# A change to a kernel

A Trainium2 kernel in raw Bass. Each change is traced through the code before it is run; then its result is given, and at the end why.

## The inputs

From the reference program:

~~~python
D_MODEL = 1024
BATCH = 1
SEQ = 1024
DEPTH = 1
DEC_BATCH = 8
DEC_SEQ = 4
PAST_LEN = 8192
PAGE_SIZE = 128
HEAD_DIM = 64
N_HEADS = 8
D_ATTN = N_HEADS * HEAD_DIM
D_CONV = D_MODEL - D_ATTN
CONV_WIDTH = 3
WINDOWS = (128, 512, 2048)
DILATIONS = (1, 4, 16)
MAX_WINDOW = max(WINDOWS)
Q_BLOCK = 128
D_IN = 3 * D_ATTN + 3 * D_CONV
D_FF = -(-8 * D_MODEL // (3 * 256)) * 256
RMS_EPS = 1e-6
ATTN_SCALE = HEAD_DIM ** -0.5
NEG_INF = -1e30
kernel_name = "hymba_longnet_shortconv_step"
_drawn_inputs = setup_inputs
def setup_inputs(seed: int = 0) -> dict:
    key = jax.random.key(seed)
    ks = jax.random.split(key, 16)
    f32 = jnp.float32
    n_buf = min(MAX_WINDOW, PAST_LEN)
    def nrm(k, shape, scale):
        return jax.random.normal(k, shape, f32) * scale
    return {
        'x_prompt': nrm(ks[0], (BATCH, SEQ, D_MODEL), 1.0),
        'x_sample': nrm(ks[1], (DEC_BATCH, DEC_SEQ, D_MODEL), 1.0),
        'state_attn_k': nrm(ks[2], (DEPTH, DEC_BATCH, n_buf, N_HEADS, HEAD_DIM), 1.0),
        'state_attn_v': nrm(ks[3], (DEPTH, DEC_BATCH, n_buf, N_HEADS, HEAD_DIM), 1.0),
        'state_conv': nrm(ks[4], (DEPTH, DEC_BATCH, CONV_WIDTH - 1, D_CONV), 1.0),
        'norm_mix_g': 1.0 + nrm(ks[5], (DEPTH, D_MODEL), 0.01),
        'w_in': nrm(ks[6], (DEPTH, D_MODEL, D_IN), D_MODEL ** -0.5),
        'w_conv': nrm(ks[7], (DEPTH, CONV_WIDTH, D_CONV), CONV_WIDTH ** -0.5),
        'w_out': nrm(ks[8], (DEPTH, D_ATTN + D_CONV, D_MODEL), (D_ATTN + D_CONV) ** -0.5),
        'norm_ffn_g': 1.0 + nrm(ks[9], (DEPTH, D_MODEL), 0.01),
        'w_gate': nrm(ks[10], (DEPTH, D_MODEL, D_FF), D_MODEL ** -0.5),
        'w_up': nrm(ks[11], (DEPTH, D_MODEL, D_FF), D_MODEL ** -0.5),
        'w_down': nrm(ks[12], (DEPTH, D_FF, D_MODEL), D_FF ** -0.5),
        'norm_final_g': 1.0 + nrm(ks[13], (D_MODEL,), 0.01),
    }
def setup_inputs(seed=0):
    import zlib
    import numpy as np
    out = dict(_drawn_inputs(seed))
    spreads = {}
    factors = {'norm_mix_g': 3.827,
     'norm_ffn_g': 39.864,
     'norm_final_g': 30.028,
     'state_attn_k': 2.942,
     'state_attn_v': 3.572}
    for name, (base, spread) in spreads.items():
        noise = np.random.default_rng([zlib.crc32(name.encode()), seed]).standard_normal(out[name].shape)
        drawn = base * np.exp(spread * noise) if base else spread * noise
        out[name] = __import__('jax').numpy.asarray(drawn.astype(out[name].dtype))
    for name, factor in factors.items():
        out[name] = (out[name] * factor).astype(out[name].dtype)
    return out
~~~

## The kernel

This version passes the check below. Parts that the changes do not touch are left out, as marked.

~~~python
from contextlib import ExitStack
import numpy as np
import concourse.bass as bass
from concourse import mybir
F32 = mybir.dt.float32
F32R = mybir.dt.float32r
I32 = mybir.dt.int32
I16 = mybir.dt.int16
ALU = mybir.AluOpType
ACT = mybir.ActivationFunctionType
AX = mybir.AxisListType
P = 128
D = 1024
KT = D // P
PROMPT = 1024
NB, NT = 8, 4
SAMP = NB * NT
TOK = PROMPT + SAMP
NC = 3
CH = TOK // NC
HEADS, HD = 8, 64
DA = HEADS * HD
PAST = 2048
FF = 2816
GROUPS = FF // (2 * P)
EPS = 1e-6
LN2, LN3 = float(np.log(2.0)), float(np.log(3.0))
MASKED = -1e30
SLOPE = [2.0 ** -(h + 1) for h in range(HEADS)]
QK_UNITS, V_UNITS, CONV_UNITS, OUT_UNITS, FFN_UNITS = 8, 4, 12, 8, 6 * GROUPS
UNITS = QK_UNITS + V_UNITS + CONV_UNITS + OUT_UNITS + FFN_UNITS
CONV0 = QK_UNITS + V_UNITS
OUT0 = CONV0 + CONV_UNITS
FFN0 = OUT0 + OUT_UNITS
RING = 3
STAGE = 2
PROWS = 4
QK_JOBS = QK_UNITS * NC
VT = PROMPT // P + 1
V_JOBS = 2 * VT
CONV_JOBS = CONV_UNITS * NC
IN_JOBS = QK_JOBS + V_JOBS + CONV_JOBS
def f32(ap):
    return ap.bitcast(F32)
def build(nc, xT, w, gains, taps, conv_state, state_k, state_v, yT, kT, v_out, conv_tail):
    with ExitStack() as ctx:
        def sb(name, shape, dt=F32):
            return ctx.enter_context(nc.sbuf_tensor(name, shape, dt))
        def sem(name):
            return ctx.enter_context(nc.semaphore(name))
        act_hi = sb("act_hi", [P, KT, TOK], F32R)
        act_lo = sb("act_lo", [P, KT, TOK], F32R)
        pair_hi = sb("pair_hi", [P, 4, TOK], F32R)
        pair_lo = sb("pair_lo", [P, 4, TOK], F32R)
        w_stage = sb("w_stage", [P, STAGE, 1024])
        w_hi = sb("w_hi", [P, RING, 1024], F32R)
# ... lines 57 to 96 left out
        last_hi, last_lo = (t[:, 0:4, :].rearrange("p k t -> p (k t)") for t in (pt_hi, pt_lo))
        silu = work[:, 2112:2112 + 2 * TOK].rearrange("p (f t) -> p f t", f=2)
        q_rows = work[0:SAMP, 3168:3168 + DA]
        h_c = acc_c = work[:, 0:TOK]
# ... lines 101 to 132 left out
        ps = ctx.enter_context(nc.psum_tensor("ps", [P, 8, 512], F32))
        qk_d = nc.dram_tensor("qk_d", [8, P, 2, TOK], F32).ap()
        v_d = nc.dram_tensor("v_d", [HEADS, P, KT, P], F32).ap()
        q_rows_d = nc.dram_tensor("q_rows_d", [SAMP, DA], F32).ap()
# ... lines 137 to 160 left out
        exped, pt_hi_done, low_done, mix_hi = sem("exped"), sem("pt_hi_done"), sem("low_done"), sem("mix_hi")
        h_sq, silu_done, hid_hi = sem("h_sq"), sem("silu_done"), sem("hid_hi")
        dve_chain = sem("dve_chain")
        mean_sq, y_done, lo_done = sem("mean_sq"), sem("y_done"), sem("lo_done")
# ... lines 165 to 171 left out
        h_done, h_ss = sem("h_done"), sem("h_ss")
        hidden, hid_lo, added = sem("hidden"), sem("hid_lo"), sem("added")
        block = ctx.enter_context(nc.Block())
        def norm_slot(which, i):
            return sq6[i % 6] if which == 0 else out32[:, 2 + i % 2, :]
        def cols(c):
            return slice(CH * c, CH * (c + 1))
        @block.sync
        def _(sp):
            def unit(u, slot=None):
                if slot is not None or u >= STAGE:
                    sp.wait_ge(w_split, 2 * (u - STAGE) + 2)
                s = u % STAGE if slot is None else slot
                sp.dma_start(w_stage[:, s, :], w[u]).then_inc(w_in[s], 16)
            unit(0)
# ... lines 187 to 193 left out
            def load_queries(n):
                b, which = divmod(n, 3)
                if which == 1:
                    sp.dma_start(qc, q_rows_d.rearrange("(b t) n -> b t n", b=NB)[b].unsqueeze(1)
                                 .broadcast_to([NT, 32, DA])).then_inc(ld_qc, 16)
                elif which == 2:
                    sp.dma_start(qn, q_rows_d.rearrange("(b t) n -> b (t n)", b=NB)[b].unsqueeze(0)
                                 .broadcast_to([P, NT * DA])).then_inc(ld_qn, 16)
            def load_keys(n):
                b, which = divmod(n, 3)
                if n >= 3:
                    sp.wait_ge(key_used, n + 1)
# ... lines 206 to 258 left out
            for p in range(4):
                for n in range(4):
                    if p < 3 and KEYS_EARLY + 4 * p + n + 3 < 3 * NB:
                        load_keys(KEYS_EARLY + 4 * p + n + 3)
                        load_queries(KEYS_EARLY + 4 * p + n + 3)
                    if n < 3 and 16 + 3 * p + n < OUT0 + 1 + STAGE:
                        unit(16 + 3 * p + n)
            sp.wait_ge(key_sum, 3 * NB)
# ... lines 267 to 276 left out
            def load_head(hh, tile):
                r = slice(HD * hh, HD * hh + HD)
                s = st_in[hh]
                for half in range(2):
                    d = slice(HD * half, HD * half + HD)
                    sp.dma_start(f32(st_q[hh][d]), qk_d[tile, r, half, 0:PROMPT]).then_inc(s, 16)
                    sp.dma_start(f32(st_khi[hh][d]), qk_d[4 + tile, r, 0, 0:PROMPT]).then_inc(s, 16)
                    sp.dma_start(f32(st_klo[hh][d]), qk_d[4 + tile, r, 1, 0:PROMPT]).then_inc(s, 16)
                sp.dma_start(f32(st_v[hh]), v_d[2 * tile + hh]).then_inc(s, 16)
# ... lines 286 to 303 left out
            for i in range(NC * KT):
                c, k = divmod(i, KT)
                sp.wait_ge(y_done, 2 * NC * KT + i + 1)
                sp.dma_start(yT[:, k, cols(c)], res[:, k, cols(c)]).then_inc(y_out, 16)
# ... lines 308 to 313 left out
        def _(pool):
# ... lines 315 to 317 left out
            chain(pool.affine_select(out=ident[:, :], in_=ident[:, :], compare_op=ALU.not_equal, fill=1.0,
                                     base=0, pattern=[[-1, P]], channel_multiplier=1))
            def split(u, slot, stage, arrived, released, hi=None, lo=None):
                pool.wait_ge(w_in[stage], arrived)
                if released is not None:
                    pool.wait_ge(job_done, released)
                    pool.tensor_tensor(gate_cell[:, 0:1], ones[:, 0:1], ones[:, 0:1], ALU.mult)
                hi, lo = (w_hi[:, slot, :], w_lo[:, slot, :]) if hi is None else (hi, lo)
                pool.tensor_copy(hi, w_stage[:, stage, :]).then_inc(w_split, 1)
                pool.wait_ge(w_split, 2 * u + 1)
                pool.tensor_tensor(lo, w_stage[:, stage, :], f32(hi), ALU.subtract).then_inc(w_split, 1)
            def straight(u):
                if u in (CONV0 - 1, UNITS - 1):
                    split(u, None, u % STAGE, 16 * (u // STAGE + 1), None, last_hi, last_lo)
                    return
                split(u, u % RING, u % STAGE, 16 * (u // STAGE + 1), jobs_through(u - RING) if u >= RING else None)
            straight(0)
            chain(pool.iota(age_i[:, :], pattern=[[-1, 1024]], base=896, channel_multiplier=1))
            for t in range(NT):
                q = slice(32 * t, 32 * t + 32)
                chain(pool.iota(age_cls_i[q, 0:3], pattern=[[-16, 3]], base=2048, channel_multiplier=-48))
                chain(pool.iota(age_cls_i[q, 3:6], pattern=[[-4, 3]], base=512, channel_multiplier=-12))
            chain(pool.iota(age_near_i[:, :], pattern=[[1, NT]], base=128, channel_multiplier=-1))
            chain(pool.iota(age_self_i[:, :, :], pattern=[[1, NT], [4, NB]], base=0, channel_multiplier=-1))
            chain(pool.affine_select(out=age_self_i[:, :, :], in_=age_self_i[:, :, :], compare_op=ALU.is_ge,
                                     fill=-1.0, base=0, pattern=[[0, NT], [-4, NB]], channel_multiplier=1))
            chain(pool.affine_select(out=age_self_i[:, :, :], in_=age_self_i[:, :, :], compare_op=ALU.is_ge,
                                     fill=-1.0, base=3, pattern=[[0, NT], [4, NB]], channel_multiplier=-1))
            chain(pool.memset(head_mask[:, :, :], 0.0))
            for t in range(NT):
                chain(pool.affine_select(out=head_mask[:, :, :], in_=head_mask[:, :, :],
                                         compare_op=ALU.not_equal, fill=1.0, base=-8 * t,
                                         pattern=[[-1, HEADS], [0, HD]], channel_multiplier=1))
            chain(pool.memset(sel_t[:, :], 1.0))
            chain(pool.affine_select(out=sel_t[:, :], in_=sel_t[:, :], compare_op=ALU.is_ge, fill=0.0,
                                     base=0, pattern=[[-8, NT]], channel_multiplier=1))
            pool.affine_select(out=sel_t[:, :], in_=sel_t[:, :], compare_op=ALU.is_ge, fill=0.0,
                               base=7, pattern=[[8, NT]], channel_multiplier=-1).then_inc(made, 1)
            straight(1)
            straight(2)
            for i in range(1, NC * KT, 2):
                c, k = divmod(i, KT)
                pool.wait_ge(hi_done, i + 1)
                pool.tensor_tensor(act_lo[:, k, cols(c)], norm_slot(0, i), f32(act_hi[:, k, cols(c)]),
                                   ALU.subtract).then_inc(pool_lo, 1)
            for u in range(3, OUT0 + 1):
                straight(u)
            def normalise(it, s):
                it, back, s = lagged(it, s)
                n = P * (s % KT + 1)
                if s % KT >= POOL_TILE:
                    pool.wait_ge(rec_done, 16 * it + s + 1 - 16 * back)
                    pool.tensor_tensor(prow[s % PROWS][:, 0:n], prow[s % PROWS][:, 0:n],
                                       row_rec[:, s % 4:s % 4 + 1].broadcast_to([P, n]),
                                       ALU.mult).then_inc(pool_normed, 1)
            def tick(it, s, first=False, last=False):
                if in_range(s - 1, first, last):
                    normalise(it, s - 1)
            for s in range(16):
                tick(0, s, first=True)
            with pool.Fori(1, 4) as it:
                for s in range(16):
                    tick(it, s)
            tick(4, 0, last=True)
            pool.wait_ge(pv_done, 4 * HEADS)
            for u in range(OUT0 + 1, FFN0 + 16):
                straight(u)
            with pool.Fori(0, 4) as it:
                for s in range(12):
                    u = FFN0 + 16 + s
                    split(12 * it + u, u % RING, u % STAGE, 96 * it + 16 * (u // STAGE + 1),
                          72 * it + jobs_through(u - RING))
            straight(UNITS - 2)
            straight(UNITS - 1)
            for j, (n, c) in enumerate(LAST_ORDER):
                pool.wait_ge(h_sq, NC * KT + j + 1)
                if n == 0:
                    pool.tensor_copy(ssum[:, cols(c)], sq6[j % 6]).then_inc(last_ss, 1)
                else:
                    pool.wait_ge(last_ss, j)
                    pool.tensor_tensor(ssum[:, cols(c)], ssum[:, cols(c)], sq6[j % 6], ALU.add).then_inc(last_ss, 1)
        @block.tensor
        def _(pe):
            def unit_ready(u):
                pe.wait_ge(w_split, 2 * u + 2)
            def three_pass(out, unit_slot, k, wcols, rhs_hi, rhs_lo, first, last):
                hi, lo = w_hi[:, unit_slot, wcols], w_lo[:, unit_slot, wcols]
                pe.matmul(out, hi, rhs_hi, start=first, stop=False)
                pe.matmul(out, hi, rhs_lo, start=False, stop=False)
                return pe.matmul(out, lo, rhs_hi, start=False, stop=last)
            def tile_job(bank, c, slot):
                for k in range(KT):
                    mm = three_pass(ps[:, bank, 0:CH], slot, k, slice(P * k, P * k + P),
                                    act_hi[:, k, cols(c)], act_lo[:, k, cols(c)], k == 0, k == KT - 1)
                mm.then_inc(job_done, 1)
            pe.wait_ge(made, 1)
            for k in range(KT):
                pe.wait_ge(sq_done, k + 1)
                for c in range(NC):
                    mm = pe.matmul(ps[:, c, 0:CH], ones[:, :], sq[k % 2][:, cols(c)], start=(k == 0), stop=(k == KT - 1))
                mm.then_inc(ss_done, 1)
            pe.wait_ge(mean_sq, NC)
            for j, (n, c) in enumerate(QK_ORDER):
                unit_ready(n)
                if n == 0:
                    pe.wait_ge(lo_done, KT // 2 * (c + 1))
                    pe.wait_ge(pool_lo, KT // 2 * (c + 1))
                if j >= 6:
                    pe.wait_ge(job_copied, j - 5)
                tile_job(j % 6, c, n % RING)
                if j == Q_ROWS_JOB:
                    pe.wait_ge(new_kept, 4)
                    for m in range(4):
                        mm = pe.transpose(ps[0:SAMP, 6, P * m:P * m + P], q_s[:, m, :], ident[:, :])
                    mm.then_inc(q_turned, 1)
            pe.wait_ge(new_kept, 8)
            for odd in range(2):
                if odd:
                    pe.wait_ge(self_scores, 1)
# ... lines 437 to 473 left out
            for p in range(4):
                for kind in range(3):
                    n = 3 * p + kind
                    unit_ready(CONV0 + n)
                    for c in range(NC):
                        j = QK_JOBS + V_JOBS + NC * n + c
                        pe.wait_ge(job_copied, j - (2 if n % 3 == 0 else 5))
                        tile_job(3 * (kind % 2) + c, c, n % RING)
                        if p == 3 and NC * kind + c in MAXIMA_BEHIND:
                            new_maxima(MAXIMA_BEHIND.index(NC * kind + c))
            pe.wait_ge(job_copied, IN_JOBS)
            def to_channels(b):
                pe.wait_ge(ob_done, b + 1)
                for n in range(4):
                    mm = pe.matmul(ps[:, 0, 32 * n + 4 * b:32 * n + 4 * b + 4], o_b[:, P * n:P * n + P],
                                   sel_t[:, :], start=True, stop=True)
                mm.then_inc(new_turned, 1)
# ... lines 491 to 514 left out
            def scores(it, s):
                it, back, s = lagged(it, s)
                hh, i = divmod(s, KT)
                if i == 0:
                    pe.wait_ge(st_in[hh], 112 * it + 112 * (1 - back))
                if not (is_first(it, back) and s < 2):
                    pe.wait_ge(biased, 16 * it + s - 1 - 16 * back)
                q = st_q[hh][:, P * i:P * i + P]
                for half, width in score_blocks(i):
                    kc = slice(512 * half, 512 * half + width)
                    out = ps[:, 2 * (s % 2) + half, 0:width]
                    pe.matmul(out, q, st_khi[hh][:, kc], start=True, stop=False)
                    mm = pe.matmul(out, q, st_klo[hh][:, kc], start=False, stop=True)
                mm.then_inc(scored, 1)
            def turn(it, s):
# ... lines 530 to 532 left out
                for f, (fs, bank, k0, nk) in enumerate(FILLS):
                    if fs != s:
                        continue
                    if not (is_first(it, back) and f < 3):
                        pe.wait_ge(pt_lo_done, 24 * it + f - 2 - 24 * back)
                    for k in range(nk):
# ... lines 539 to 541 left out
            def values(it, s):
                it, back, s = lagged(it, s)
                u = s // 2
                hh, i = divmod(s, KT)
                pe.wait_ge(pt_lo_done, 24 * it + fills_through(s) - 24 * back)
                if not (is_first(it, back) and u == 0):
                    pe.wait_ge(o_sum, 8 * it + u - 8 * back)
                for k in range(i + 1):
# ... lines 550 to 554 left out
            def tick(it, s, first=False, last=False):
                if (s - VALUES_LAG) % 2 == 1 and in_range(s - VALUES_LAG, first, last):
                    values(it, s - VALUES_LAG)
                if in_range(s - TURN_LAG, first, last):
                    turn(it, s - TURN_LAG)
                if not last:
                    scores(it, s)
# ... lines 562 to 572 left out
            def sum_of_squares(which, c):
                pe.wait_ge((h_ss, last_ss)[which], chunk_end(which, c))
                if which == 0 and c == 2:
                    pe.wait_ge(mean_sq, NC + 1)
                bank = 6 + c % 2 if which == 0 else c
                pe.matmul(ps[:, bank, 0:CH], ones[:, :], ssum[:, cols(c)], start=True, stop=True).then_inc(ss_all, 1)
            for j, (n, c) in enumerate(OUT_ORDER):
# ... lines 580 to 582 left out
                for k in range(KT):
                    hi, lo = (act_hi, act_lo) if k < 4 else (pair_hi, pair_lo)
                    mm = three_pass(ps[:, j % 6, 0:CH], (OUT0 + n) % RING, k, slice(P * k, P * k + P),
                                    hi[:, k % 4, cols(c)], lo[:, k % 4, cols(c)], k == 0, k == KT - 1)
# ... lines 587 to 589 left out
            def gate_up(it, g, first=False):
                if first:
                    for i, (n, c) in enumerate(FIRST_GATES):
                        if n == 0:
                            pe.wait_ge(lo_done, LOWS + KT * (c + 1))
                        unit_ready(FFN0 + n)
                        tile_job(3 * n + c, c, (FFN0 + n) % RING)
                        if i == 0:
                            sum_of_squares(0, 2)
                for n in range(2 if first else 0, 4):
                    u = FFN0 + n if first else FFN0 + 6 * g - 2 + n
                    unit_ready(12 * it + u)
                    for c in range(NC):
# ... lines 603 to 608 left out
            def down(it, g, last=False):
                u0 = UNITS - 2 if last else FFN0 + 6 * (g + 1) + 2
                unit_ready(u0 + 1 if last else 12 * it + u0 + 1)
                pe.wait_ge(hid_lo, 12 * it + 6 * g + 6)
                if last:
                    pe.wait_ge(added, NC * KT * (GROUPS - 1))
                else:
                    pe.wait_ge(hidden, 12 * it + 6 * (g + 1) + 1)
                for i in range(NC * KT):
                    n, c = LAST_ORDER[i] if last else divmod(i, NC)
                    if i >= 2:
                        if last:
# ... lines 621 to 623 left out
                    for f in range(2):
                        hi, lo = (last_hi, last_lo) if last and f else (w_hi[:, (u0 + f) % RING], w_lo[:, (u0 + f) % RING])
                        hi, lo = hi[:, P * n:P * n + P], lo[:, P * n:P * n + P]
                        out = ps[:, 6 + i % 2, 0:CH]
                        x_hi, x_lo = (t[:, 2 * (g % 2) + f, cols(c)] for t in (pair_hi, pair_lo))
                        pe.matmul(out, hi, x_hi, start=(f == 0), stop=False)
                        pe.matmul(out, hi, x_lo, start=False, stop=False)
                        mm = pe.matmul(out, lo, x_hi, start=False, stop=(f == 1))
                    mm.then_inc(job_done, 1)
                    if last and i in LAST_SUMS_BEHIND:
                        sum_of_squares(1, LAST_SUMS_BEHIND.index(i))
                if last:
# ... lines 636 to 643 left out
        def _(act):
            def copy(out, in_):
                return act.activation(out, in_, ACT.Copy)
            def take_root(which, c):
                act.wait_ge(mean_sq, NC * which + c + 1)
                act.activation(rstd[:, cols(c)], rstd[:, cols(c)], ACT.Sqrt).then_inc(root, 1)
            def normal_hi(which, c):
                for k in range(KT):
                    i = KT * c + k
                    act.wait_ge(y_done, NC * KT * which + i + 1)
                    copy(act_hi[:, k, cols(c)], norm_slot(which, i)).then_inc(hi_done, 1)
# ... lines 655 to 698 left out
            def exponentials(it, s):
                act.wait_ge(biased, 16 * it + s + 1)
                n = P * (s % KT + 1)
                act.activation(prow[s % PROWS][:, 0:n], prow[s % PROWS][:, 0:n], ACT.Exp, scale=-1.0,
                               bias=row_neg[:, s % 4:s % 4 + 1],
                               accum_out=row_sum[:, s % 4:s % 4 + 1]).then_inc(exped, 1)
            def high(it, s):
                it, back, s = lagged(it, s)
                u = s // 2
                for f, (fs, bank, k0, nk) in enumerate(FILLS):
                    if fs != s:
                        continue
                    act.wait_ge(turned, 24 * it + f + 1 - 24 * back)
                    if not (is_first(it, back) and u < 2):
                        act.wait_ge(pv_done, 8 * it + u - 1 - 8 * back)
                    copy(pts_hi[u % 2][:, k0:k0 + nk, P * (s % 2):P * (s % 2) + P],
                         ps[:, bank, 0:P * nk].rearrange("p (k t) -> p k t", k=nk)).then_inc(pt_hi_done, 1)
            def lower_half(it, s):
                it, back, s = lagged(it, s)
                u = s // 2
                act.wait_ge(pv_done, 8 * it + u + 1 - 8 * back)
                if not (is_first(it, back) and u < 2):
                    act.wait_ge(o_sum, 8 * it + u - 1 - 8 * back)
                copy(o_low[u % 2], ps[HD:P, 7, 0:256]).then_inc(low_done, 1)
            def outputs(it, s):
                it, back, s = lagged(it, s)
                u = s // 2
                r = slice(HD * (u // 4), HD * (u // 4) + HD)
                act.wait_ge(o_sum, 8 * it + u + 1 - 8 * back)
                copy(act_hi[r, it - back, 256 * (u % 4):256 * (u % 4) + 256], o32[u % 2][r]).then_inc(mix_hi, 1)
            def tick(it, s, first=False, last=False):
                if not last:
                    exponentials(it, s)
                if (s - HALF_LAG) % 2 == 1 and in_range(s - HALF_LAG, first, last):
                    lower_half(it, s - HALF_LAG)
                if in_range(s - HIGH_LAG, first, last):
                    high(it, s - HIGH_LAG)
                if (s - MIX_LAG) % 2 == 1 and in_range(s - MIX_LAG, first, last):
                    outputs(it, s - MIX_LAG)
# ... lines 738 to 744 left out
            def square(which, j):
                n, c = H_ORDERS[which][j]
                act.wait_ge(h_done, NC * KT * which + j + 1)
                if j >= 6:
                    act.wait_ge((h_ss, last_ss)[which], j - 5)
                act.activation(sq6[j % 6], res[:, n, cols(c)], ACT.Square).then_inc(h_sq, 1)
# ... lines 751 to 757 left out
            def gates(it, g, first=False):
                job = OUT_JOB0 + 24 if first else 72 * it + FFN_JOB0 + 36 * g
                for i in range(6):
                    f, c = FIRST_GATES[i] if first else divmod(i, NC)
                    act.wait_ge(job_done, job + i + 1)
                    if not first:
                        act.wait_ge(hid_lo, 12 * it + 6 * (g - 1) + i + 1)
                    act.activation(silu[:, f, cols(c)], ps[:, 3 * f + c, 0:CH], ACT.Silu).then_inc(silu_done, 1)
                for i in range(6):
                    f, c = divmod(i, NC)
                    act.wait_ge(hidden, 12 * it + 6 * g + i + 1)
                    if not first:
                        act.wait_ge(job_done, job)
                    copy(pair_hi[:, 2 * (g % 2) + f, cols(c)], silu[:, f, cols(c)]).then_inc(hid_hi, 1)
            gates(0, 0, first=True)
            with act.Fori(0, 5) as it:
# ... lines 774 to 781 left out
        def _(dve):
            chain = Chain(dve, dve_chain)
            def count_steps(out, age, age_i, n_i, a, b, scale):
                yield chain(dve.tensor_copy(age, age_i))
                yield chain(dve.tensor_scalar(n_i, age_i, 3, None, ALU.bitwise_and))
                yield chain(dve.tensor_scalar(b, n_i, 0.0, None, ALU.is_equal))
                yield chain(dve.scalar_tensor_tensor(a, age, 512.0, b, ALU.is_le, ALU.mult))
                yield chain(dve.scalar_tensor_tensor(a, age, 128.0, a, ALU.is_le, ALU.add))
                yield chain(dve.tensor_scalar(n_i, age_i, 15, None, ALU.bitwise_and))
                yield chain(dve.tensor_scalar(b, n_i, 0.0, None, ALU.is_equal))
                yield chain(dve.scalar_tensor_tensor(b, age, 2048.0, b, ALU.is_le, ALU.mult))
                yield chain(dve.tensor_tensor(a, a, b, ALU.add))
# ... lines 794 to 799 left out
            def count_log(*args):
                for _ in count_steps(*args):
                    pass
            def mean_square(which, c):
                if which == 0:
                    dve.wait_ge(ss_done, KT)
                else:
                    dve.wait_ge(ss_all, NC * (which - 1) + c + 1)
                bank = 6 + c % 2 if which == 1 else c
                dve.tensor_scalar(rstd[:, cols(c)], ps[:, bank, 0:CH], 1.0 / D, EPS, ALU.mult, ALU.add).then_inc(mean_sq, 1)
            def normal(which, c, k, dst):
                if k == 0:
                    dve.wait_ge(root, NC * which + c + 1)
                    chain(dve.reciprocal(rstd[:, cols(c)], rstd[:, cols(c)]))
                dve.scalar_tensor_tensor(dst, res[:, k, cols(c)], g_sb[:, which, k:k + 1], rstd[:, cols(c)],
                                         ALU.mult, ALU.mult).then_inc(y_done, 1)
            def norm(which, c):
                def low(i):
                    k = i % KT
                    if which == 0 and k % 2:
                        return
                    dve.wait_ge(hi_done, NC * KT * which + i + 1)
                    dve.tensor_tensor(act_lo[:, k, cols(c)], norm_slot(which, i), f32(act_hi[:, k, cols(c)]),
                                      ALU.subtract).then_inc(lo_done, 1)
                for k in range(KT):
                    i = KT * c + k
                    if which == 0 and i >= 6:
                        dve.wait_ge((lo_done, pool_lo)[k % 2], i // 2 - 2)
                    elif which and i >= 2:
                        dve.wait_ge(lo_done, LOWS + i - 1)
                    normal(which, c, k, norm_slot(which, i))
                    if k >= 1:
                        low(i - 1)
                low(KT * c + KT - 1)
            dve.wait_ge(consts_in, 48)
            for c in range(NC):
# ... lines 836 to 839 left out
            def low_part(j, hi, lo, src, wait):
                dve.wait_ge(part_hi, wait)
                dve.tensor_tensor(lo, src, f32(hi), ALU.subtract).then_inc(part_lo, 1)
            def keys(n):
                b, which = divmod(n, 3)
                if which < 2:
                    k_blk, ld = ((k_far, ld_far), (k_mid, ld_mid))[which]
# ... lines 847 to 866 left out
            for j in range(QK_JOBS + V_JOBS):
                dve.wait_ge(job_copied, j + 1)
                src, hl = out32[:, j % 2, :], out_hl[:, j % 2, :]
                if j < QK_JOBS:
                    n, c = QK_ORDER[j]
                    if c == NC - 1:
                        keep, scale = (q_s, HD ** -0.5) if n < 4 else (k_s, 1.0)
                        dve.tensor_scalar(keep[:, n % 4, :], src[:, CH - SAMP:CH], scale, None,
                                          ALU.mult).then_inc(new_kept, 1)
                    hi, lo = hl[:, 0:CH], hl[:, CH:2 * CH]
                else:
                    vb, tt = divmod(j - QK_JOBS, VT)
                    src = src[:, 0:256].rearrange("p (h d) -> p h d", h=4)
                    parts = hl[:, 0:512].rearrange("p (h s d) -> p h s d", h=4, s=2)
                    hi, lo = parts[:, :, 0, :], parts[:, :, 1, :]
                if j >= QK_JOBS and tt == VT - 1:
                    dve.tensor_copy(v_s[:, 256 * vb:256 * vb + 256],
                                    out32[0:SAMP, j % 2, 0:256]).then_inc(part_lo, 1)
# ... lines 885 to 899 left out
            def new_tokens_shift():
# ... lines 901 to 907 left out
                for s, age, cnt, n in ((s_cls, age_cls, cnt_cls, P), (s_near, age_near, cnt_near, P),
                                       (s_self, age_self, cnt_self, SAMP)):
                    a3 = age[:, :].unsqueeze(2) if s is not s_self else age[:, :].rearrange("p (t b) -> p t b", t=NT)
                    c3 = cnt[:, :].unsqueeze(2) if s is not s_self else cnt[:, :].rearrange("p (t b) -> p t b", t=NT)
                    for h in range(HEADS):
                        view = s[:, :, :, h]
# ... lines 914 to 930 left out
                own = s_self[:, :, :, :].rearrange("p t b h -> p (t b h)")
                chain(dve.tensor_tensor(near, near, ps[:, 6, 0:256], ALU.subtract))
                chain(dve.tensor_tensor(own, own, ps[0:SAMP, 6, 0:256], ALU.subtract))
                for t in range(NT):
                    q = slice(32 * t, 32 * t + 32)
                    v = s_cls[q, :, :, :].rearrange("p j b h -> p j (b h)")
                    ins = dve.tensor_tensor(v, v, ps[q, 6, 64 * t:64 * t + 64].unsqueeze(1).broadcast_to([32, 6, 64]),
                                            ALU.subtract)
                    if t < NT - 1:
                        chain(ins)
                ins.then_inc(shifted, 1)
            for p in range(4):
# ... lines 943 to 953 left out
                for k in range(3):
                    w_k = taps_sb[:, p, k:k + 1]
                    for acc, u in ((acc_c[:, 0:PROMPT], u_c[:, k:k + PROMPT]), (acc_s, u_s[:, :, k:k + NT])):
                        if k == 0:
                            chain(dve.tensor_scalar(acc, u, w_k, None, ALU.mult))
                        else:
                            chain(dve.scalar_tensor_tensor(acc, u, w_k, acc, ALU.mult, ALU.add))
# ... lines 961 to 966 left out
                chain(dve.tensor_tensor(y_c, acc_c, b_c, ALU.mult))
                chain(dve.tensor_copy(pair_hi[:, p, :], y_c))
                dve.tensor_tensor(pair_lo[:, p, :], y_c, f32(pair_hi[:, p, :]), ALU.subtract).then_inc(conv_free, 1)
            dve.wait_ge(conv_free, 5)
            dve.wait_ge(new_exp, 10)
# ... lines 972 to 981 left out
            for b in range(NB):
# ... lines 983 to 988 left out
                for _ in range(2):
                    next(tables, None)
            dve.wait_ge(new_turned, NB)
            dve.tensor_copy(o_s, ps[:, 0, 0:P]).then_inc(new_mixed, 1)
# ... lines 993 to 995 left out
            dve.tensor_tensor(act_lo[:, 0:4, PROMPT:TOK], o4, f32(act_hi[:, 0:4, PROMPT:TOK]),
                              ALU.subtract).then_inc(new_mixed, 1)
            dve.wait_ge(new_mixed, 2)
            def head_bias(hh):
                chain(dve.scalar_tensor_tensor(bias_h[hh], age_f, neg8slope[:, 0:1], count8, ALU.mult, ALU.add))
                chain(dve.tensor_scalar(neg8slope[:, :], neg8slope[:, :], 0.5, None, ALU.mult))
            def reciprocals(it, s):
                it, back, s = lagged(it, s)
                dve.wait_ge(exped, 16 * it + s + 1 - 16 * back)
                dve.reciprocal(row_rec[:, s % 4:s % 4 + 1], row_sum[:, s % 4:s % 4 + 1]).then_inc(rec_done, 1)
            def biased_scores(it, s):
                hh, i = divmod(s, KT)
                n = P * (i + 1)
                dve.tensor_tensor_reduce(
                    prow[s % PROWS][:, 0:n],
                    ps[:, 2 * (s % 2):2 * (s % 2) + 2, :].rearrange("p a b -> p (a b)")[:, 0:n],
                    bias_h[hh][:, 896 - P * i:1024], -HD ** -0.5, 3e38, ALU.add, ALU.min,
                    row_neg[:, s % 4:s % 4 + 1]).then_inc(biased, 1)
            def normalise(it, s):
                it, back, s = lagged(it, s)
                n = P * (s % KT + 1)
                if s % KT >= POOL_TILE:
                    return
                dve.wait_ge(rec_done, 16 * it + s + 1 - 16 * back)
                dve.tensor_scalar(prow[s % PROWS][:, 0:n], prow[s % PROWS][:, 0:n], row_rec[:, s % 4:s % 4 + 1], None,
                                  ALU.mult).then_inc(normed, 1)
            def low_probs(it, s):
                it, back, s = lagged(it, s)
                u = s // 2
                for f, (fs, bank, k0, nk) in enumerate(FILLS):
                    if fs != s:
                        continue
                    dve.wait_ge(pt_hi_done, 24 * it + f + 1 - 24 * back)
                    qs = slice(P * (s % 2), P * (s % 2) + P)
                    dve.tensor_tensor(pts_lo[u % 2][:, k0:k0 + nk, qs],
                                      ps[:, bank, 0:P * nk].rearrange("p (k t) -> p k t", k=nk),
                                      f32(pts_hi[u % 2][:, k0:k0 + nk, qs]), ALU.subtract).then_inc(pt_lo_done, 1)
            def outputs(it, s):
                it, back, s = lagged(it, s)
                u = s // 2
                r = slice(HD * (u // 4), HD * (u // 4) + HD)
                if not (is_first(it, back) and u < 2):
                    dve.wait_ge(mix_lo, 8 * it + u - 1 - 8 * back)
                dve.wait_ge(low_done, 8 * it + u + 1 - 8 * back)
                dve.tensor_tensor(o32[u % 2][r], ps[0:HD, 7, 0:256], o_low[u % 2], ALU.add).then_inc(o_sum, 1)
            def mixed(it, s):
                it, back, s = lagged(it, s)
                u = s // 2
                r = slice(HD * (u // 4), HD * (u // 4) + HD)
                qs = slice(256 * (u % 4), 256 * (u % 4) + 256)
                dve.wait_ge(mix_hi, 8 * it + u + 1 - 8 * back)
                dve.tensor_tensor(act_lo[r, it - back, qs], o32[u % 2][r], f32(act_hi[r, it - back, qs]),
                                  ALU.subtract).then_inc(mix_lo, 1)
            def tick(it, s, first=False, last=False):
                if not last:
                    if s % KT == BIAS_TICK:
                        head_bias((s // KT + 1) % 2)
                    dve.wait_ge(scored, 16 * it + s + 1)
                    if not (first and s < PROWS):
                        back = 1 if s < PROWS else 0
                        dve.wait_ge(turned, 24 * it + fills_through((s - PROWS) % 16) - 24 * back)
                if in_range(s - 1, first, last):
                    reciprocals(it, s - 1)
                if not last:
                    biased_scores(it, s)
                if (s - SUM_LAG) % 2 == 1 and in_range(s - SUM_LAG, first, last):
                    outputs(it, s - SUM_LAG)
                if in_range(s - 1, first, last):
                    normalise(it, s - 1)
                if in_range(s - LOW_LAG, first, last):
                    low_probs(it, s - LOW_LAG)
                if (s - MIX_LOW_LAG) % 2 == 1 and in_range(s - MIX_LOW_LAG, first, last):
                    mixed(it, s - MIX_LOW_LAG)
            head_bias(0)
            for s in range(16):
                tick(0, s, first=True)
            with dve.Fori(1, 4) as it:
                start = chain.loop(it - 1, HEAD_CHAIN, 3)
                for s in range(16):
                    tick(it, s)
                chain.end(start)
            for s in range(LAST_TICKS):
                tick(4, s, last=True)
            def add_product(which, j):
                n, c = H_ORDERS[which][j]
                dve.wait_ge(job_done, (OUT_JOB0, LAST_JOB0)[which] + j + 1)
                if which == 0:
                    dve.wait_ge(x2_in[n], 16)
                bank = j % 6 if which == 0 else 6 + j % 2
                dve.tensor_tensor(res[:, n, cols(c)], ps[:, bank, 0:CH], res[:, n, cols(c)],
                                  ALU.add).then_inc(h_done, 1)
            def add_squares(j):
                n, c = OUT_ORDER[j]
                dve.wait_ge(h_sq, j + 1)
                if n == 0:
                    dve.tensor_copy(ssum[:, cols(c)], sq6[j % 6]).then_inc(h_ss, 1)
                else:
                    dve.wait_ge(h_ss, OUT_ORDER.index((n - 1, c)) + 1)
                    dve.tensor_tensor(ssum[:, cols(c)], ssum[:, cols(c)], sq6[j % 6], ALU.add).then_inc(h_ss, 1)
            for j in range(NC * KT):
                add_product(0, j)
                if j >= 1:
                    add_squares(j - 1)
                if j in SUMS_BEHIND:
                    mean_square(1, SUMS_BEHIND.index(j))
                    norm(1, SUMS_BEHIND.index(j))
            add_squares(NC * KT - 1)
            mean_square(1, 2)
            norm(1, 2)
            def hidden_of(it, g, first=False):
                job = OUT_JOB0 + 24 + 6 if first else 72 * it + FFN_JOB0 + 36 * g + 6
                def low(i):
                    f, c = divmod(i, NC)
                    dve.wait_ge(hid_hi, 12 * it + 6 * g + i + 1)
                    dve.tensor_tensor(pair_lo[:, 2 * (g % 2) + f, cols(c)], silu[:, f, cols(c)],
                                      f32(pair_hi[:, 2 * (g % 2) + f, cols(c)]), ALU.subtract).then_inc(hid_lo, 1)
                for i in range(6):
                    f, c = divmod(i, NC)
                    dve.wait_ge(job_done, job + i + 1)
                    dve.wait_ge(silu_done, 12 * it + 6 * g + (FIRST_GATES.index((f, c)) if first else i) + 1)
                    dve.tensor_tensor(silu[:, f, cols(c)], ps[:, 3 * f + c, 0:CH], silu[:, f, cols(c)],
                                      ALU.mult).then_inc(hidden, 1)
                    if i >= 1:
                        low(i - 1)
                low(5)
            hidden_of(0, 0, first=True)
            with dve.Fori(0, 5) as it:
                for g in (1, 2):
                    hidden_of(it, g)
                    for i in range(NC * KT):
                        n, c = divmod(i, NC)
                        dve.wait_ge(job_done, 72 * it + FFN_JOB0 + 36 * g + 12 + i + 1)
                        dve.tensor_tensor(res[:, n, cols(c)], ps[:, 6 + i % 2, 0:CH], res[:, n, cols(c)],
                                          ALU.add).then_inc(added, 1)
            tiles = []
            for j in range(NC * KT):
                add_product(1, j)
                if tiles:
                    normal(2, *tiles.pop(0))
                if j - 1 in LAST_SUMS_BEHIND:
                    c = LAST_SUMS_BEHIND.index(j - 1)
                    mean_square(2, c)
                    tiles += [(c, k, res[:, k, cols(c)]) for k in range(KT)]
            for tile in tiles:
                normal(2, *tile)
            mean_square(2, 2)
            for k in range(KT):
                normal(2, 2, k, res[:, k, cols(2)])
class Chain:
    def __init__(self, eng, sem):
        self.eng, self.sem, self.base, self.n = eng, sem, 0, 0
    def __call__(self, ins):
        ins.then_inc(self.sem, 1)
        self.n += 1
        self.eng.wait_ge(self.sem, self.base + self.n)
    def loop(self, it, per, turns):
        self.base, self.per, self.turns = it * per, per, turns
        return self.n
    def end(self, start):
        assert self.n - start == self.per, (self.n - start, self.per)
        self.base, self.n = 0, start + self.per * self.turns
QK_ORDER = [(n, c) for c in range(NC) for n in (0, 1)] + [(n, c) for n in range(2, QK_UNITS) for c in range(NC)]
OUT_ORDER = [(n, c) for n in range(OUT_UNITS - 3) for c in range(NC)] + [
    (n, c) for c in range(NC) for n in range(OUT_UNITS - 3, OUT_UNITS)]
LAST_ORDER = [(n, c) for c in range(NC) for n in range(KT)]
FIRST_GATES = [(f, c) for c in range(NC) for f in range(2)]
H_ORDERS = [OUT_ORDER, LAST_ORDER]
Q_ROWS_JOB = 13
KEYS_EARLY = 12
FIRST_KEYS_BEHIND = [7, 8, 9]
KEYS_BEHIND = [18 + 2 * n for n in range(KEYS_EARLY)]
MAXIMA_BEHIND = [4, 5, 6]
HEAD_CHAIN = 2 * 2
TURN_LAG, VALUES_LAG = 3, 5
HIGH_LAG, HALF_LAG, MIX_LAG = 1, 3, 4
LOW_LAG, SUM_LAG, MIX_LOW_LAG = 2, 4, 6
LAST_TICKS = MIX_LOW_LAG + 1
BIAS_TICK = 1
POOL_TILE = 2
OUT_JOB0 = IN_JOBS
FFN_JOB0 = OUT_JOB0 + 24 + 12 - 36
LAST_JOB0 = OUT_JOB0 + 24 + 12 + 36 * (GROUPS - 1)
LOWS = NC * KT // 2
SUMS_BEHIND = [18, 22]
LAST_SUMS_BEHIND = [11, 19]
def chunk_end(which, c):
    return max(j for j, (n, cc) in enumerate(H_ORDERS[which]) if cc == c) + 1
def jobs_through(u):
    if u < QK_UNITS:
        return QK_ORDER.index((u, NC - 1)) + 1
    if u < CONV0:
        return QK_JOBS + VT * ((u - QK_UNITS) // 2 + 1)
    if u < OUT0:
        return QK_JOBS + V_JOBS + NC * (u - CONV0 + 1)
    if u < FFN0:
        return IN_JOBS + OUT_ORDER.index((u - OUT0, NC - 1)) + 1
    if u < FFN0 + 2:
        return IN_JOBS + len(OUT_ORDER) + FIRST_GATES.index((u - FFN0, NC - 1)) + 1
    if u < FFN0 + 4:
        return IN_JOBS + NC * (u - OUT0 + 1)
    g, s = divmod(u - FFN0 - 4, 6)
    base = OUT_JOB0 + 24 + 12 + 36 * g
    return base + (NC * (s + 1) if s < 4 else 36)
def parts_before(j):
    return sum(1 for i in range(j % 2, j, 2) if not (i >= QK_JOBS and (i - QK_JOBS) % VT == VT - 1))
def rows_before(j):
    return sum(1 for i in range(j % 2, j, 2) if i >= QK_JOBS // 2)
PARTS_STORED = [parts_before(QK_JOBS + V_JOBS), parts_before(QK_JOBS + V_JOBS + 1)]
ROWS_STORED = [rows_before(QK_JOBS + V_JOBS), rows_before(QK_JOBS + V_JOBS + 1)]
def fills():
    out = []
    for s in range(2 * KT):
        i = s % KT
        if i < 4:
            out.append((s, 0, i + 1))
        else:
            out += [(s, 0, 4), (s, 4, i - 3)]
    return [(s, 4 + f % 3, k0, n) for f, (s, k0, n) in enumerate(out)]
FILLS = fills()
def lagged(it, s):
    return it, (1 if s < 0 else 0), s % 16
def is_first(it, back):
    return isinstance(it, int) and it - back == 0
def in_range(s, first, last):
    return s >= 0 if first else s < 0 if last else True
def norstd_through(s):
    return sum(1 for i in range(s + 1) if (i % KT >= POOL_TILE) == (s % KT >= POOL_TILE))
def fills_through(s):
    return sum(1 for f in FILLS if f[0] <= s)
def score_blocks(i):
    n = P * (i + 1)
    return [(0, max(256, n))] if n <= 512 else [(0, 512), (1, max(256, n - 512))]
def weight_units(w_in, w_out, w_gate, w_up, w_down):
    def tile(w, c):
        return w[:, c:c + P].reshape(KT, P, P).transpose(1, 0, 2).reshape(P, 1024)
    def wide(w, c, half):
        return w[512 * half:512 * half + 512, c:c + 256].reshape(4, P, 256).transpose(1, 0, 2).reshape(P, 1024)
    def gates(g):
        return [tile(w_gate, 256 * g), tile(w_gate, 256 * g + P), tile(w_up, 256 * g), tile(w_up, 256 * g + P)]
    def downs(g):
        return [w_down[256 * g + P * f:256 * g + P * f + P, :] for f in range(2)]
    units = [tile(w_in, P * n) for n in range(8)]
    units += [wide(w_in, 2 * DA + 256 * vb, half) for vb in range(2) for half in range(2)]
    for p in range(4):
        units += [tile(w_in, 3 * DA + off + P * p) for off in (0, 2 * (D - DA), D - DA)]
    units += [tile(w_out, P * n) for n in range(KT)]
    units += gates(0)
    for g in range(1, GROUPS):
        units += gates(g) + downs(g - 1)
    units += downs(GROUPS - 1)
    return np.ascontiguousarray(np.stack(units))
def kernel(x_prompt, x_sample, state_attn_k, state_attn_v, state_conv, norm_mix_g, w_in, w_conv, w_out,
# ... lines 1248 to 1265 left out
    args = [nc.dram_tensor(f"in_{n}", v.shape, F32, kind="ExternalInput").ap() for n, v in arrays.items()]
    args += [nc.dram_tensor(f"out_{n}", s, F32, kind="ExternalOutput").ap() for n, s in outs.items()]
# ... lines 1268 to 1273 left out
    tail = tail.transpose(2, 1, 0).reshape(18, D - DA)
    return (a(y[:PROMPT])[None], a(y[PROMPT:]).reshape(NB, NT, D),
            a(k[:PROMPT])[None, None], a(v[:PROMPT])[None, None], a(tail[:2])[None, None],
            a(k[PROMPT:]).reshape(1, NB, NT, HEADS, HD), a(v[PROMPT:]).reshape(1, NB, NT, HEADS, HD),
            a(tail[2:]).reshape(1, NB, 2, D - DA))
~~~

## The check

Each version is built for the chip and then run in the instruction-level simulator with its race detector on. The run must end, and the outputs must be finite and agree with the reference within bounds. A version can fail by a data race, a semaphore race, a deadlock, NaN or inf, wrong values, a read of memory that it has not written, or a refusal by the build. The simulator fills memory that was never written with NaN and refuses most reads of bytes that still belong to an earlier tile.

## Change 1, to the kernel above

~~~diff
--- before.py
+++ after.py
@@ -379,15 +379,27 @@
                 for s in range(16):
                     tick(it, s)
             tick(4, 0, last=True)
+            def hidden_low(it, u):
+                g, half = lows_behind(u)
+                if g is None:
+                    return
+                for i in range(NC * half, NC * half + NC):
+                    f, c = divmod(i, NC)
+                    pool.wait_ge(hid_hi, 12 * it + 6 * g + i + 1)
+                    pool.tensor_tensor(pair_lo[:, 2 * (g % 2) + f, cols(c)], silu[:, f, cols(c)],
+                                       f32(pair_hi[:, 2 * (g % 2) + f, cols(c)]), ALU.subtract).then_inc(hid_lo, 1)
             pool.wait_ge(pv_done, 4 * HEADS)
             for u in range(OUT0 + 1, FFN0 + 16):
                 straight(u)
+                hidden_low(0, u)
             with pool.Fori(0, 4) as it:
                 for s in range(12):
                     u = FFN0 + 16 + s
                     split(12 * it + u, u % RING, u % STAGE, 96 * it + 16 * (u // STAGE + 1),
                           72 * it + jobs_through(u - RING))
+                    hidden_low(it, u)
             straight(UNITS - 2)
+            hidden_low(0, UNITS - 2)
             straight(UNITS - 1)
             for j, (n, c) in enumerate(LAST_ORDER):
                 pool.wait_ge(h_sq, NC * KT + j + 1)
@@ -1104,20 +1116,12 @@
             norm(1, 2)
             def hidden_of(it, g, first=False):
                 job = OUT_JOB0 + 24 + 6 if first else 72 * it + FFN_JOB0 + 36 * g + 6
-                def low(i):
-                    f, c = divmod(i, NC)
-                    dve.wait_ge(hid_hi, 12 * it + 6 * g + i + 1)
-                    dve.tensor_tensor(pair_lo[:, 2 * (g % 2) + f, cols(c)], silu[:, f, cols(c)],
-                                      f32(pair_hi[:, 2 * (g % 2) + f, cols(c)]), ALU.subtract).then_inc(hid_lo, 1)
                 for i in range(6):
                     f, c = divmod(i, NC)
                     dve.wait_ge(job_done, job + i + 1)
                     dve.wait_ge(silu_done, 12 * it + 6 * g + (FIRST_GATES.index((f, c)) if first else i) + 1)
                     dve.tensor_tensor(silu[:, f, cols(c)], ps[:, 3 * f + c, 0:CH], silu[:, f, cols(c)],
                                       ALU.mult).then_inc(hidden, 1)
-                    if i >= 1:
-                        low(i - 1)
-                low(5)
             hidden_of(0, 0, first=True)
             with dve.Fori(0, 5) as it:
                 for g in (1, 2):
@@ -1196,6 +1200,11 @@
     g, s = divmod(u - FFN0 - 4, 6)
     base = OUT_JOB0 + 24 + 12 + 36 * g
     return base + (NC * (s + 1) if s < 4 else 36)
+def lows_behind(u):
+    if u in (FFN0 + 5, FFN0 + 6):
+        return 0, u - FFN0 - 5
+    g, s = divmod(u - FFN0 - 3, 6)
+    return (g, s) if g >= 1 and s < 2 else (None, None)
 def parts_before(j):
     return sum(1 for i in range(j % 2, j, 2) if not (i >= QK_JOBS and (i - QK_JOBS) % VT == VT - 1))
 def rows_before(j):
~~~

### Trace

1. The diff, in order.
 - Pool block: adds `hidden_low(it, u)`. It waits on `hid_hi`, reads `silu` and `pair_hi`, writes `pair_lo` and increments `hid_lo`.
 - Pool calls: after each straight unit 25..47, after each split in `Fori(0, 4)`, and after unit `UNITS - 2`.
 - Vector block: `hidden_of` loses `low`, that is six `hid_hi` waits, six subtracts and six `hid_lo` increments per group.
 - Module: adds `lows_behind(u)`. Shapes, banks and allocation are unchanged.

2. Constants. CONV0=12, OUT0=24, FFN0=32, GROUPS=11, FFN units 66, UNITS=98. Gates of group 0 are units 32..35. For g≥1, the gates are 6g+30..6g+33 and downs(g-1) are 6g+34 and 6g+35. Downs(10) are 96 and 97.

3. Is every low produced exactly once and in order?
 - Straight phase: u=25 gives divmod(-10,6)=(-2,2), so None. u=35 gives (0,0), rejected by g>=1; u=36 likewise. u=37 and 38 give (0,0) and (0,1) by the first branch. u=41 and 42 give (1,0) and (1,1). u=47 gives (2,0).
 - Loop, it=0: u=48 gives (2,1), 53 gives (3,0), 54 gives (3,1), 59 gives (4,0).
 - it=1: u=48 stands for unit 60, and 12+12+3+1=28 is group 4, second half.
 - it=3: u=59 waits 36+24+1=61..63, group 10 first half. Then `hidden_low(0, 96)` has divmod(61,6)=(10,1) and waits 64..66.
 The sequence runs 1..66 without a gap. The last `down` needs 66 if its arguments resolve to group 10. Parity 2*(g%2) is unaffected by 12*it, which is two groups per trip.

4. Does the half match the tile index? `range(NC * half, NC * half + NC)` with divmod(i,3) gives f=half, c=0..2. This is the order of ACT's `copy(pair_hi...)` loop, whose i-th copy raises `hid_hi` to 6g+i+1.

5. Is Pool's read of `silu` ordered behind the vector multiply? ACT does `act.wait_ge(hidden, 12 * it + 6 * g + i + 1)`, then copies and increments `hid_hi` on completion. Pool's wait on `hid_hi` therefore covers both the multiply and the copy. Closed.

6. May ACT overwrite `silu` while Pool still reads? In group g, ACT waits `hid_lo, 12 * it + 6 * (g - 1) + i + 1` before the i-th Silu. For g=1, i=0 that is 1, raised when Pool's subtract of group 0 tile 0 completes. Its multiply by the vector engine comes only after `silu_done`. Pool's increment now closes the same interval. The Trainium skill's GPSIMD page says completion means that the written data has landed and reads are drained, so this increment is sufficient.

7. Write of `pair_lo` against PE's reads two groups back. ACT's copy for g waits `job_done, job`, job=FFN_JOB0+36g. With FFN_JOB0=OUT_JOB0, group 2 waits OUT_JOB0+72, all of down(0). Pool starts behind `hid_hi`, so it inherits this. For group 0, the Silu waits job_done≥OUT_JOB0+25, beyond all 24 output jobs that read the convolution halves in `pair_lo`. For group 1, job is OUT_JOB0+36. The next rewrite of `pair_hi` in g+2 is behind down(g), which waits `hid_lo` 6g+6, so Pool's read of `pair_hi` is finished.

8. Can Pool, now blocking between weight splits, starve the jobs it waits for? Group 0:
 - After unit 37, Pool waits hid_hi 1..3. These need hidden 1..3, jobs OUT_JOB0+31..33, the up tile of unit 34. The first Silus need units 32 and 33. All are already split.
 - Unit 38 is released by jobs_through(35)=OUT_JOB0+36. Its half needs jobs 34..36 from unit 35. Ready.
 
9. Group 1:
 - Unit 41 is released by jobs_through(38)=OUT_JOB0+36+9=+45. Its low half needs hidden 7..9, jobs +43..+45, the same count.
 - ACT's Silus of group 1 need hid_lo 1..6, issued by Pool after units 37 and 38, earlier in its queue.
 - Unit 42 is released by jobs_through(39)=+48; the second half needs jobs +46..+48.
 - Unit 43 needs +72, all of down(0). `down` needs units 40 and 41, hid_lo 6 and hidden 7. All are available; the vector engine adds down(0) after `hidden_of`, which no longer waits on `hid_hi`.
 No cycle.

10. A middle trip, it=1: unit 60 (u=48) is the second half of group 4. The gates of group 4 are units 54..57, up tile f=1 is 57, and the release is jobs_through(57). The split order puts 57 three places earlier. Unit 65 (u=53), group 5 first half, needs unit 62, also three earlier.

11. The end: unit 95 is released through unit 92, the up tile f=0 of group 10. Unit 96 is released through 93, f=1. Then unit 97 goes into `last_hi, last_lo`. Last `down` waits on unit 97 and hid_lo; Pool's last lows need only gate jobs, ahead of that `down`. The load of 97 waits on the split of unit 95, already done. No cycle.

12. What order did the removed vector waits carry? Six `hid_hi` waits and the same-engine completion of the lows.
 - Residual adds touch `res` and banks 6 and 7, not `silu` or `pair`.
 - The next multiply rewrites `silu` behind `silu_done`, which follows the old tile's `hid_lo`.
 - `add_product(1, j)` waits on jobs of last `down`, which follow the lows.
 - Final ACT squares into `sq6` are behind `h_done`, hence later still.
 PSUM reuse by gate_up is partly left out (603 to 608). The multiply still increments `hidden` and ACT still increments `silu_done`; a wait on `hid_lo` of the previous group would also be met by step 9.

13. Semaphore races: all `hid_lo` increments now come from Pool alone, all `hid_hi` increments from ACT alone. The counts are monotone over the loops, with no clear printed. Closed by the single producer.

14. Operand legality: `silu` is a view of `work`, `pair_*` is SBUF. Pool touches no PSUM here. The vector multiply keeps the PSUM read. F32 minus a bitcast F32R into F32R is what Pool already does for `act_lo`. Both inputs span 128 partitions. Register waits have the form of a multiple of it plus a constant, as in `split`. Names `silu`, `hid_hi`, `hid_lo` and `cols` are defined in the enclosing function; `lows_behind` is a module function defined before the call.

15. Neighbours on Pool: each low follows the split's subtract, which writes `w_lo`, and precedes the next split's copy into another slot. They share no bytes. `pair_lo` is not read on Pool. The shared port with the vector engine costs time only.

16. Weighing. No fault was found. The riskiest new access is Pool's read of `silu` while ACT moves to the next group; `act.wait_ge(hid_lo, 12 * it + 6 * (g - 1) + i + 1)` closes it. The riskiest stall, Pool waiting after unit 41, is closed by the release count +45 equalling the count needed. The remaining doubt is in the unseen lines of gate_up and down. The forecast is a pass.

Verdict before the run: it passes the check (chance of passing: 90 in 100).

### Result

The version passed the check. It also gave the right result on a Trainium2 chip.

## Why change 1 passed

A near version deadlocked:

~~~text
DeadlockException: Deadlock detected!
simulate(): machine quiescent with 24 timeline(s) still parked — deadlock:
  core 0 I-1402: parked on SemWait { wait: SyncWait { sync_type: semaphore, id: 161, ant_name: Some("h_sq"), wait_mode: sem_ge_imm, wait_value: Some(25), wait_reg: None }, receive_overhead_ns: 35 }
  core 0 I-632: parked on SemWait { wait: SyncWait { sync_type: semaphore, id: 166, ant_name: Some("y_done"), wait_mode: sem_ge_imm, wait_value: Some(49), wait_reg: None }, receive_overhead_ns: 0 }
[cut]
~~~

From that version to this one:

~~~diff
--- before.py
+++ after.py
@@ -1202,8 +1202,8 @@
     return base + (NC * (s + 1) if s < 4 else 36)
 def lows_behind(u):
-    if u < FFN0 + 5:
-        return None, None
-    g, s = divmod(u - FFN0 - 5, 6)
-    return (g, s) if s < 2 else (None, None)
+    if u in (FFN0 + 5, FFN0 + 6):
+        return 0, u - FFN0 - 5
+    g, s = divmod(u - FFN0 - 3, 6)
+    return (g, s) if g >= 1 and s < 2 else (None, None)
 def parts_before(j):
     return sum(1 for i in range(j % 2, j, 2) if not (i >= QK_JOBS and (i - QK_JOBS) % VT == VT - 1))
~~~

The easiest place to break is the coverage of `lows_behind(u)`. Every group must get its six lows from some Pool unit before the last `down`, which waits for `12 * it + 6 * g + 6`, 66 for group 10. `g, s = divmod(u - FFN0 - 3, 6)` puts group g at units 35+6g and 36+6g. For group 10 these are 95 (last trip, s=11) and 96, where `hidden_low(0, UNITS - 2)` stands. Group 0 has its own line, which puts it at 37 and 38 where the formula would give 35 and 36.

The near version used `divmod(u - FFN0 - 5, 6)`: group g at 37+6g and 38+6g. Group 9 lands on 91 and 92, but group 10 on 97 and 98. No call follows 97, and 98 does not exist. `hid_lo` stops at 60.

The message fits. `h_sq` 25 is `NC * KT + j + 1` for j=0, so Pool had finished every split. `y_done` 49 is the wait of the first `yT` store, `2 * NC * KT + i + 1`. Both lie downstream of the last `down`. The two printed lines do not name the wait on `hid_lo`, so that link is derived from the code. The rule is in the code: increments issued must reach the awaited count.

The trace in hindsight. The forecast was right. Step 3 decided it: it ran `lows_behind` through straight units, loop trips and unit 96, and found 1..66 without a gap, which is exactly where the near version stops at 60. Steps 8 to 11 close the other risk, that Pool waits for a job needing a later split; the releases +45, +48 and +72 recount correctly. 

Step 3 left open which group the last `down` gets, and step 12 rested on left-out `gate_up` lines for the reuse of PSUM banks. The simulator pass settles both for the simulator. The right result on the chip adds that one run there came out correct; it does not prove every ordering.

To carry over. When per-group work moves into another engine's unit loop through an index function, enumerate the units actually visited, the last group and the calls outside the loop included, and compare the total increments with the largest count awaited.
